# A change to a kernel

A Trainium2 kernel in Tile. Each change is traced through the code before it is run; then its result is given, and at the end why.

## The inputs

From the reference program:

~~~python
D_MODEL = 1024
BATCH = 1
SEQ = 1024
DEPTH = 2
CTX_LEN = 256
GRID_W = 64
N_MIXERS = 3
MIXER_POOL = 0
MIXER_ATTN = 1
MIXER_RET = 2
POOL_WINDOWS = (2, 4, 8, 16)
POOL_GROUP = D_MODEL // 4
ATTN_HEADS = 8
ATTN_KV_HEADS = 2
ATTN_HEAD_DIM = D_MODEL // ATTN_HEADS
ATTN_GROUP = ATTN_HEADS // ATTN_KV_HEADS
Q_BLOCK = 128
ROPE_THETA = 10000.0
RET_HEADS = 4
RET_DK = D_MODEL // RET_HEADS
RET_DV = 2 * D_MODEL // RET_HEADS
RET_CHUNK = 128
D_FF = 2816
CONV_WIDTH = 3
EPS = 1e-6
kernel_name = 'hybrid_pool_gqa_retention_convffn_dit'
_drawn_inputs = setup_inputs
def setup_inputs(seed: int = 0) -> dict:
    key = jax.random.key(seed)
    ks = jax.random.split(key, 22)
    n_pool, n_attn, n_ret = _layer_counts()
    d = D_MODEL
    def nrm(k, shape):
        return jax.random.normal(k, shape, jnp.float32)
    def w(k, shape, fan_in, gain=1.0):
        return nrm(k, shape) * (gain * fan_in ** -0.5)
    def ones_noise(k, shape):
        return 1.0 + 0.05 * nrm(k, shape)
    decay_base = jnp.asarray(np.log(2.0 ** (5 + np.arange(RET_HEADS)) - 1.0).astype(np.float32))
    return {
        'x': nrm(ks[0], (BATCH, SEQ, d)),
        'c': nrm(ks[1], (BATCH, d)),
        'ctx': nrm(ks[2], (BATCH, CTX_LEN, d)),
        'c_ctx': nrm(ks[3], (d,)),
        'ada_w': w(ks[4], (DEPTH, d, 6 * d), d, 0.5),
        'ada_b': 0.01 * nrm(ks[5], (DEPTH, 6 * d)),
        'norm_w': ones_noise(ks[6], (DEPTH, 2, d)),
        'pool_w': w(ks[7], (n_pool, 4, POOL_GROUP, POOL_GROUP), POOL_GROUP),
        'pool_b': 0.01 * nrm(ks[8], (n_pool, d)),
        'pool_scale': ones_noise(ks[9], (n_pool, d)),
        'attn_w_qkv': w(ks[10], (n_attn, d, (ATTN_HEADS + 2 * ATTN_KV_HEADS) * ATTN_HEAD_DIM), d),
        'attn_q_gain': ones_noise(ks[11], (n_attn, ATTN_HEAD_DIM)),
        'attn_k_gain': ones_noise(ks[12], (n_attn, ATTN_HEAD_DIM)),
        'attn_w_o': w(ks[13], (n_attn, ATTN_HEADS * ATTN_HEAD_DIM, d), ATTN_HEADS * ATTN_HEAD_DIM),
        'ret_w_in': w(ks[14], (n_ret, d, 2 * RET_HEADS * RET_DK + 2 * RET_HEADS * RET_DV), d),
        'ret_decay_logit': decay_base[None, None, :] + 0.1 * nrm(ks[15], (n_ret, 2, RET_HEADS)),
        'ret_gn_w': ones_noise(ks[16], (n_ret, RET_HEADS * RET_DV)),
        'ret_w_out': w(ks[17], (n_ret, RET_HEADS * RET_DV, d), RET_HEADS * RET_DV),
        'ffn_w_up': w(ks[18], (DEPTH, d, 2 * D_FF), d),
        'ffn_conv_w': w(ks[19], (DEPTH, CONV_WIDTH, 2 * D_FF), CONV_WIDTH),
        'ffn_conv_b': 0.01 * nrm(ks[20], (DEPTH, 2 * D_FF)),
        'ffn_w_down': w(ks[21], (DEPTH, D_FF, d), D_FF),
    }
def setup_inputs(seed=0):
    import zlib
    import numpy as np
    out = dict(_drawn_inputs(seed))
    spreads = {}
    factors = {'ctx': 8.0,
     'c_ctx': 3.441,
     'ada_b': 3.839,
     'pool_b': 8.0,
     'pool_scale': 3.914,
     'attn_q_gain': 8.0,
     'attn_k_gain': 8.0,
     'ffn_conv_b': 8.0}
    for name, (base, spread) in spreads.items():
        noise = np.random.default_rng([zlib.crc32(name.encode()), seed]).standard_normal(out[name].shape)
        drawn = base * np.exp(spread * noise) if base else spread * noise
        out[name] = __import__('jax').numpy.asarray(drawn.astype(out[name].dtype))
    for name, factor in factors.items():
        out[name] = (out[name] * factor).astype(out[name].dtype)
    return out
~~~

## The kernel

This version passes the check below. Parts that the changes do not touch are left out, as marked.

~~~python
from contextlib import ExitStack
import numpy as np
import concourse.bass as bass
import concourse.tile as tile
from concourse import mybir
from concourse.masks import make_identity
from concourse._compat import with_exitstack
F32 = mybir.dt.float32
F32R = mybir.dt.float32r
AF = mybir.ActivationFunctionType
ALU = mybir.AluOpType
AX = mybir.AxisListType
PSUM = bass.MemoryType.PSUM
DRAM = bass.MemoryType.DRAM
P = 128
D = 1024
KT = D // P
LAT = 1024
CTX = 256
TOK = LAT + CTX
NT = TOK // P
NLT = LAT // P
DFF = 2816
NJ = DFF // P
# ... lines 25 to 47 left out
def _band_table():
# ... lines 49 to 51 left out
    for g, w in enumerate(WINDOWS):
# ... lines 53 to 63 left out
@with_exitstack
def backbone(ctx: ExitStack, tc: tile.TileContext, io, out: bass.AP):
    nc = tc.nc
    x_in = io["x"].rearrange("b s d -> (b s) d")
    ctx_in = io["ctx"].rearrange("b s d -> (b s) d")
    ada_w = io["ada_w"]
# ... lines 70 to 76 stand in the diff
    cp = ctx.enter_context(tc.tile_pool(name="const", bufs=1))
    pp = ctx.enter_context(tc.tile_pool(name="psum", bufs=1, space=PSUM))
    ident = cp.tile([P, P], F32, name="ident")
    ones = cp.tile([P, 2, 32], F32, name="ones")
    c_t = cp.tile([P, KT, 32], F32, name="c_t")
    cols = cp.tile([P, 160], F32, name="cols")
    conv = [cp.tile([P, 4, 2 * NJ], F32, name=f"conv{l}") for l in range(2)]
# ... lines 84 to 93 left out
    def at(kb, *shape, r=False):
        n, o = int(np.prod(shape)), int(round(kb * 1024))
        key = o, n, r
        if key not in placed:
            placed[key] = nc.alloc_sbuf_tensor_at(
                f"a{o}_{n}{'r' if r else ''}", [P, n], F32R if r else F32, offset=arena0 + o).ap()
        v = placed[key]
        if len(shape) == 2:
            v = v.rearrange("p (a b) -> p a b", b=shape[1])
        elif len(shape) == 3:
            v = v.rearrange("p (a b c) -> p a b c", b=shape[1], c=shape[2])
        return v
    class Ring:
        def __init__(self, items):
            self.items, self.n = list(items), 0
        def __call__(self):
            self.n += 1
            return self.items[(self.n - 1) % len(self.items)]
    def bank(b):
        return psum[:, b * 512 : (b + 1) * 512]
    tm_lat, tm_ctx = at(TM, NLT, D), at(TM + 4 * NLT, NT - NLT, D)
    def tm(i, *cut):
        v = tm_lat[:, i] if i < NLT else tm_ctx[:, i - NLT]
        return v[:, cut[0] : cut[1]] if cut else v
# ... lines 118 to 125 left out
    def split(hi, lo, src, lo_eng=None):
        nc.scalar.copy(hi, src)
        (lo_eng or nc.gpsimd).tensor_tensor(out=lo, in0=src, in1=hi.bitcast(F32), op=ALU.subtract)
    def mm3(ps, lh, ll, rh, rl, first, last, shared=False):
        nc.tensor.matmul(ps, lh, rh, start=first, stop=False, skip_group_check=shared)
        nc.tensor.matmul(ps, lh, rl, start=False, stop=False, skip_group_check=shared)
        nc.tensor.matmul(ps, ll, rh, start=False, stop=last, skip_group_check=shared)
# ... lines 133 to 145 left out
        for fn in fns:
            todo.append((t, len(todo), fn))
    raw = Ring(at(160 + 4 * q, D) for q in range(4))
# ... lines 149 to 174 left out
    def row_mm(ps, src, s, first, groups=range(4)):
# ... lines 176 to 178 left out
    for i in range(NT):
        src = x_in[i * P : (i + 1) * P] if i < NLT else ctx_in[(i - NLT) * P : (i - NLT + 1) * P]
# ... lines 181 to 190 left out
        for dst, src, c in ((gateb, io["ada_b"], 2 * D), (gates, io["pool_scale"], 0), (poolb, io["pool_b"], 0)):
# ... lines 192 to 210 left out
        while loads and loads[0][0] in used:
            loads.pop(0)[1]()
    def queue_ada(n, kb):
        def fn():
# ... lines 215 to 298 left out
    def window(kt, o, n):
# ... lines 300 to 302 left out
        tiles = list(range(o // P, (o + n) // P))
        tiles += [i for i in (tiles[0] - 1, tiles[-1] + 1) if so <= i * P < so + sn]
        parts = []
        for i in tiles:
            first = i * P - w // 2 + 1
# ... lines 308 to 314 left out
        hi, lo = (d[:, o : o + n] for d in dts[kt])
        split(hi, lo, ps[:, 0:n], nc.vector)
    def fold_scale(s, kt):
        g, b = divmod(kt, 2)
        hi, lo, a = pwl[s][0][:, g, b], pwl[s][1][:, g, b], mod[:, 0, 1, s, kt : kt + 1]
# ... lines 320 to 328 left out
        row_parts(x, at(141, 256, r=True), at(142, 256), gate_t)
# ... lines 330 to 333 left out
    def mix(i):
        s = int(i >= NLT)
        ps = pairs()
        for g in range(4):
            for b in range(2):
                hi, lo = (d[:, i * P : (i + 1) * P] for d in dts[2 * g + b])
# ... lines 340 to 368 left out
        row_parts(x, at(129, 256, r=True), at(130, 256), bias_t)
# ... lines 370 to 388 left out
    slots = 2 * (raw_kb + (96, 100, 104, 108)) + 2 * (raw_kb + (104, 108, 112, 116)) + 2 * raw_kb
# ... lines 390 to 444 left out
    h2 = {0: (at(0, KT, 512, r=True), at(16, KT, 512, r=True)),
          512: (at(32, KT, 512, r=True), at(48, KT, 512, r=True)),
          LAT: (at(64, KT, CTX, r=True), at(72, KT, CTX, r=True))}
    hfr = Ring(at(120 + q, CTX) for q in range(4))
    T3 = 0.648
    def hl(kb, *shape):
        n = int(np.prod(shape)) / 256
        return at(kb, *shape, r=True), at(kb + n, *shape, r=True)
    def play(pe, acts):
        acts = sorted(acts, key=lambda a: a[0])
        t = n = 0
        for dur, fn in pe:
            while n < len(acts) and acts[n][0] <= t + 1e-6:
                acts[n][1]()
                n += 1
            fn()
            t += dur
        for _, fn in acts[n:]:
# ... lines 463 to 468 stand in the diff
    w_up0 = io["ffn_w_up"][0].rearrange("(k p) f -> p k f", p=P)
    feat0 = {0: at(176, KT, 512), 512: at(192, KT, 512)}
    flo0 = {0: at(176, KT, 512, r=True), 512: at(192, KT, 512, r=True)}
    t_f32 = (feat0[0][:, :HK], feat0[512][:, HK:], feat0[512][:, :HK], feat0[0][:, HK:])
    t_sp = [(at(o, HK, 512, r=True), lo) for o, lo in
            zip((136, 104, 144, 96), (flo0[0][:, :HK], flo0[512][:, HK:], flo0[512][:, :HK], flo0[0][:, HK:]))]
# ... lines 475 to 485 stand in the diff
    cs_early = at(112, LAT), at(116, LAT)
    wr0 = {}
    def w0_load(j):
        for part in range(2):
            wr0[j, part] = at(raw_kb[2 * (j % 2) + part], KT, P)
            c = part * DFF + j * P
            nc.sync.dma_start(wr0[j, part], w_up0[:, :, c : c + P])
    def w0_make(j, op):
        g, v = wr0[j, 0], wr0[j, 1]
        a11, a12, a21, a22 = g[:, :HK], g[:, HK:], v[:, :HK], v[:, HK:]
        def tt(o, x, y, f):
            nc.gpsimd.tensor_tensor(out=o, in0=x, in1=y, op=f)
        src = {"a11": a11, "a12": a12, "a21": a21, "a22": a22, "s1": sfa, "s2": sfb, "s3": sfa, "s4": sfb}[op]
        if op == "s2":
            tt(sfa, a21, a22, ALU.add)
            tt(sfb, sfa, a11, ALU.subtract)
        elif op == "s3":
            tt(sfa, a11, a21, ALU.subtract)
        elif op == "s4":
            tt(sfb, a12, sfb, ALU.subtract)
        split(*place[j, op], src)
    STEP = {1: "a11", 2: "a12", 3: "s4", 4: "a22", 5: "s1", 6: "s2", 7: "s3", "Ga": "a11", "Gb": "a12", "Va": "a21", "Vb": "a22"}
# ... lines 508 to 514 left out
    def step0(j, p):
        wh, wl = place[j, STEP[p]]
# ... lines 517 to 523 left out
        def mm(k):
            mm3(ps, wh[:, k], wl[:, k], xhi[:, k], xlo[:, k], first and not k, last_ and k == HK - 1, True)
        return [(T3 * n / 512, lambda k=k: mm(k)) for k in range(HK)]
    def plain0(j, half, o):
        ps = bank(((0, 4), (2, 6))[j][half] + o // 512)
        def mm(k):
            wh, wl = place[j, PLAIN[2 * half + k // HK]]
            mm3(ps, wh[:, k % HK], wl[:, k % HK], h2[o][0][:, k], h2[o][1][:, k], not k, k == KT - 1)
        return [(T3, lambda k=k: mm(k)) for k in range(KT)]
    def plus(out_, ps, other):
        nc.vector.tensor_tensor(out=out_, in0=ps, in1=other, op=ALU.add)
    def conv_ops(l, j, half, dst, src, n):
# ... lines 536 to 538 left out
        def tap(t):
            d = t - 1
            lo, hi = max(0, -d), min(n, n - d)
# ... lines 542 to 576 left out
    def queue_up(j):
        for p in range(2):
            def fn(p=p):
# ... lines 580 to 596 left out
    for _, _, fn in sorted(todo, key=lambda e: e[:2]):
        fn()
    def turn_h2(o, kt, pt):
# ... lines 600 to 605 left out
        hi, lo = (h[:, kt] for h in h2[o])
# ... lines 607 to 618 left out
    def t0_subs(q):
        b11, b21 = feat0[0][:, q], feat0[0][:, HK + q]
        b12, b22 = feat0[512][:, q], feat0[512][:, HK + q]
# ... lines 622 to 632 left out
    pe, end, use = turns[:3], {}, {}
    rest = turns[3:]
    def put(items, j=None, p=None, every=0, also=()):
# ... lines 636 to 660 left out
    for half in range(2):
        put(plain0(0, half, 512))
    end0 = span(pe) + 0.05
    for half in range(2):
# ... lines 665 to 669 left out
    order += [(last, p) for p in (1, 6, 2, "Ga", "Gb", 5, 7, "Va", "Vb", 3, 4)]
    for j, p in order:
        put(step0(j, p), j, p)
    acts = [(1, lambda: rstd_of(4, NLT))] + [(2, lambda i=i: norm2(i, i > 5)) for i in range(4, NLT)]
    acts += [(t_man, lambda: ctx.enter_context(tc.manual_schedule()))]
    acts += [(t_lat + 0.01 * q, lambda q=q: t0_subs(q)) for q in range(HK)]
    acts += [(t_lat + 2 + n, lambda m=m: t0_hi(m)) for n, m in enumerate((1, 0, 2, 3))]
    acts += [(t_lat + 6 + n, lambda m=m: t0_lo(m)) for n, m in enumerate((1, 0, 2, 3))]
    for j, t in ((0, end0), (1, end1)):
        acts += ctx_acts(j, end[j, "Gb"], end[j, "Vb"]) + lat_acts(j, t - 0.7 + 1.3 * j, t - 0.7, t + 4 + 6 * j, 3.8 + 4.5 * j)
    acts += [(t_raw + 0.1 * n, lambda op=op: w0_make(1, op)) for n, op in enumerate(PLAIN)]
    t_made = 0
    for j in range(2, NJ):
        if j < last:
            acts.append((max(t_made, use[j, "a11"][0] - 9) + 0.01, lambda j=j: w0_load(j + 1)))
        for n, op in enumerate(OPS):
            old = [e for e in use if place[e] is place[j, op] and e[0] < j]
            t = max([use[e][1] for e in old] + [use[j, op][0] - 9, t_made + 0.02, end0 + (5 if n > 1 else 0) if j == 2 else 0])
            t_made = t
            acts.append((t, lambda j=j, op=op: w0_make(j, op)))
# ... lines 690 to 749 stand in the diff
    ada_list = [(u, k) for u in range(6) for k in range(KT)]
    ADA0 = 3 * KT
    small = Ring((None,))
    def acc_of(u, s):
        return accs[2 * u + s if u < 2 else 0 if u == 2 else 4]
    def ada_row1(n):
        return arow[n >= ADA0][n % 2]
    def ada_load(n):
        u, k = ada_list[n]
        nc.sync.dma_start(ada_row1(n), ada_w[1, k * P : (k + 1) * P, u * D : (u + 1) * D])
    def ada_op(n):
        u, k = ada_list[n]
        streams = 2 if u < 2 else 1
        def op(s):
            acc, cc, wt = acc_of(u, s), c_t[:, k, s : s + 1], ada_row1(n)
            if n < ADA0 and k == 0:
                nc.vector.tensor_scalar(out=acc, in0=wt, scalar1=cc, scalar2=None, op0=ALU.mult)
            elif n < ADA0:
                nc.vector.scalar_tensor_tensor(out=acc, in0=wt, scalar=cc, in1=acc, op0=ALU.mult, op1=ALU.add)
# ... lines 769 to 775 left out
    def ada_reduce(u):
        streams = 2 if u < 2 else 1
        av = [acc_of(u, s) for s in range(streams)]
        row = av[0][:, 0:256] if u < 3 else at(136, 256)
        bias = adab[1][:, u * 8 : u * 8 + 8].rearrange("p (j b) -> p b j", b=2)
        def add_up():
            ps = small()[:, 0:256]
            for s, acc in enumerate(av):
                for j in range(4):
                    nc.tensor.matmul(
                        ps[32 * j : 32 * j + 32], ones[:, s], acc[:, j * 256 : (j + 1) * 256],
                        start=s == 0, stop=s == streams - 1, tile_position=(0, 32 * j))
            nc.vector.tensor_copy(row, ps)
        def turn():
            ptv = turned_rows(row, small())
            for s in range(streams):
                nc.vector.tensor_tensor(out=mod[:, 1, u, s].rearrange("p (j b) -> p b j", b=2), in0=ptv[:, :, :, s],
                                        in1=bias, op=ALU.add)
            if u in (1, 4):
                scale_cols(1, u // 3, streams)
        r = [add_up, turn]
        if u in rows:
            r.append(lambda: to_row(mod[:, 1, u, 0], 1, rows[u], small(), av[0][:, 256 : 256 + P] if u < 3 else at(147, P)))
        return r
# ... lines 800 to 812 left out
    def wq_load(cg, q):
        wt = (wq_raw if cg == 2 else raw)().rearrange("p (k f) -> p k f", k=2)
        nc.sync.dma_start(wt, w_qkv[:, 2 * q : 2 * q + 2, cg * 512 : (cg + 1) * 512])
        wraws[cg, q] = wt
    def wq_split(cg, q, eng=None):
        hi, lo = (w[:, 2 * q : 2 * q + 2] for w in wq[cg])
        split(hi, lo, wraws.pop((cg, q)), eng)
# ... lines 820 to 822 left out
        nc.scalar.activation(xh, tm(i), AF.Square, accum_out=st[:, 0, i : i + 1])
# ... lines 824 to 826 left out
        nc.scalar.activation(xh, tm(i), AF.Copy, scale=st[:, 2, i : i + 1])
    def turn_half(i, l, sub, hf, xh, f, pt, on_act=False):
# ... lines 829 to 831 left out
        for q in range(4):
# ... lines 833 to 837 left out
            else:
                nc.vector.tensor_scalar(out=o, in0=pt[:, q * P : (q + 1) * P], scalar1=sc, scalar2=sh,
                                        op0=ALU.mult, op1=ALU.add)
    def turn_tile(i, l, sub, xh, f, hi, lo, banks, on_act=False):
        for hf in range(2):
            turn_half(i, l, sub, hf, xh, f, banks(), on_act)
        split(hi, lo, f.rearrange("p (k t) -> p k t", k=KT))
    def prep_a(i):
        if i < NLT:
            nc.sync.dma_start(x2_d[i * P : (i + 1) * P], tm(i))
        norm_a(i, xh_)
    def rope_in(i):
        nc.sync.dma_start(css[i % 2].rearrange("p a b -> p (a b)"), io["rope"][i * P : (i + 1) * P])
    def prep_s(i):
        norm_b(i, xh_)
    def prep_b(i, hf, pt, on_act=False):
        turn_half(i, 1, 0, hf, xh_, xf_, pt, on_act)
        if hf:
# ... lines 856 to 862 stand in the diff
        qk = qks[i % 2]
        ps = []
        def mm(k):
            if not k:
                ps.append(mmb() if bank_ is None else bank_)
            mm3(ps[0], hh[:, k], hlo[:, k], wh[:, k], wl[:, k], k == 0, k == KT - 1)
        def evac():
            if cg < 2:
                nc.scalar.copy(qk[:, 4 * cg : 4 * cg + 4].rearrange("p h d -> p (h d)"), ps[0])
            else:
                nc.scalar.copy(qk[:, HEADS:NH].rearrange("p h d -> p (h d)"), ps[0][:, 0:256])
                nc.scalar.copy(vlat[:, i] if i < NLT else vc[:, i - NLT], ps[0][:, 256:512])
        return [(T3, lambda k=k: mm(k)) for k in range(KT)] + [(0, evac)]
    def shape_qk(i, which, part):
        lat = i < NLT
# ... lines 878 to 880 left out
        qv, tmp = qk[:, h0:h1], (qtmp7 if i == NLT - 1 and which == "q" else qtmp)[:, h0:h1]
# ... lines 882 to 897 left out
    def rope_ops(i, which):
# ... lines 899 to 910 left out
        def sines():
            eng.tensor_tensor(out=tv[:, 0], in0=x1b, in1=sinv, op=ALU.mult)
            dve.tensor_tensor(out=tv[:, 1], in0=x2b, in1=sinv, op=ALU.mult)
        def step(x, y, op):
            return lambda: dve.tensor_tensor(out=x, in0=x, in1=y, op=op)
        return [sines, step(x2b, cosv, ALU.mult), step(x1b, cosv, ALU.mult),
                step(x1b, tv[:, 1], ALU.subtract), step(x2b, tv[:, 0], ALU.add)]
    def turn_q(i, banks, halves=(0, 1)):
        for hf in halves:
# ... lines 920 to 922 left out
            nc.scalar.copy(tm(i, hf * 512, (hf + 1) * 512), pt)
    def turn_k(i, pt=None):
        pt = tp() if pt is None else pt
        for q in range(KVH):
            nc.tensor.transpose(pt[:, q * P : (q + 1) * P], qks[i % 2][:, HEADS + q], ident)
        kv_ = pt[:, 0 : KVH * P].rearrange("p (h t) -> p h t", h=KVH)
        split(kth[:, :, i * P : (i + 1) * P], ktl[:, :, i * P : (i + 1) * P], kv_, nc.vector)
    nc.vector.tensor_scalar(out=gain[:, 0], in0=gain[:, 0], scalar1=HD ** -0.5, scalar2=None, op0=ALU.mult)
# ... lines 931 to 1000 stand in the diff
        if i > 1:
            body += [(0.9, lambda i=i: turn_q(i - 2, tp))]
        if i == 0:
            body.insert(5, (0.2, lambda: turn_k(8)))
        if i == 1:
            body.insert(5, (0.2, lambda: turn_k(0)))
        body += prep_items(i + 1, tp) + project(i, 0)
        if i == 0:
            body += [(0.2, lambda: turn_k(9))]
        body += project(i, 1)
        acts += [(base + 16, lambda i=i: rope_in(i + 1))]
        acts += shape_acts(i, "k", base + (7.5 if i else 5.45), base + 9.5, base + 10)
        if i + 2 < NLT:
            acts += [(base + 7.2, lambda i=i: prep_a(i + 2)), (base + 10.5, lambda i=i: prep_s(i + 2))]
        end = base + span(body)
        acts += shape_acts(i, "q", *(end + 0.1, end + 1.5, end + (13 if i < NLT - 2 else 14)))
# ... lines 1017 to 1034 left out
    def score(u, h):
# ... lines 1036 to 1038 left out
        parts = ((0, 512), (512, 512), (1024, 256)) if par == 0 else ((256, 512), (768, 512), (0, 256))
# ... lines 1040 to 1106 left out
    NTOT = NU * NT
    small.items = ptb.items
# ... lines 1109 to 1115 left out
    slots = [n for n in range(NT, NTOT) if n % NT in (4, 8)]
# ... lines 1117 to 1122 left out
        for m, fn in enumerate(sums):
# ... lines 1124 to 1128 left out
    side.update((n, lambda k=k: v_split(k, nc.vector)) for n, k in ((2, 4), (3, 6)))
# ... lines 1130 to 1154 left out
        for fn in extra.get(n, ()):
# ... lines 1156 to 1162 left out
    mmb = Ring(bank(b) for b in (0, 1, 2, 3))
    tp = Ring(bank(b) for b in (4, 5, 6, 7))
# ... lines 1165 to 1174 left out
    def turn3(i):
# ... lines 1176 to 1178 left out
        hi, lo = (h[:, :, (i % 4) * P : (i % 4 + 1) * P] for h in h3[i // 4 * 512])
# ... lines 1180 to 1185 left out
    HK = KT // 2
    g_d = [dram.tile([P, LAT], F32, name=f"g_d{j}") for j in range(NJ)]
    sg_d = [dram.tile([2, P, LAT], F32, name=f"sg_d{f}") for f in range(NJ // 2)]
    tw_d = [dram.tile([2, P, D], F32, name=f"tw_d{f}") for f in range(NJ // 2)]
# ... lines 1190 to 1218 left out
    def w_sums(j):
        g, v = wraw[j, 0], wraw[j, 1]
        sf = sf_of(j)
        a11, a12, a21, a22 = g[:, :HK], g[:, HK:], v[:, :HK], v[:, HK:]
# ... lines 1223 to 1227 left out
        (hi, lo), src = (gate_of(j), wraw[j, 0]) if which == 5 else (
            sums_of(j)[which], sf_of(j)[which] if which < 4 else wraw[j, 1][:, HK:])
# ... lines 1230 to 1239 left out
    def product(j, p):
        gw = gate_of(j)
        wh, wl = {1: tuple(w[:, :HK] for w in gw), 2: tuple(w[:, HK:] for w in gw), 3: sums_of(j)[3],
                  4: sums_of(j)[4], 5: sums_of(j)[0], 6: sums_of(j)[1], 7: sums_of(j)[2]}[p]
        xhi, xlo = xs[p]
        ps, first = bank(banks_of(j)[p]), p in (1, 6, 3, 7)
        def mm(k):
            mm3(ps, wh[:, k], wl[:, k], xhi[:, k], xlo[:, k], first and not k, k == HK - 1, True)
        return [(T3, lambda k=k: mm(k)) for k in range(HK)]
    def plain(half, o):
        wh, wl = (gate_early[0], value_early)[half]
# ... lines 1251 to 1253 left out
    def plus(out_, ps, other):
        nc.vector.tensor_tensor(out=out_, in0=ps, in1=other, op=ALU.add)
    def up_acts(j, end):
# ... lines 1257 to 1259 left out
        def ident(half):
            f = half * NJ + j
            src = psum[:, b[1] * 512 : (b[1] + 2) * 512] if half == 0 else psum[:, 4 * 512 : 6 * 512]
            nc.scalar.activation(cs1[half], src, AF.Identity, scale=cv[:, 1, f : f + 1], bias=cv[:, 3, f : f + 1])
        def tap(half, t):
# ... lines 1265 to 1267 left out
            lo, hi = max(0, -d), min(LAT, LAT - d)
# ... lines 1269 to 1280 left out
        if not j:
            fns, t = [fn for _, fn in conv_of(0, 0, 0)], end[0, "value"]
# ... lines 1283 to 1295 left out
    def t_op(m, part, eng):
        q = slice(0, 3) if part == 0 else slice(3, 4)
        view = [t.rearrange("p k (q t) -> p q k t", t=P)[:, q] for t in tfs]
        b11, b12 = feat[:, 0:4, :HK][:, q], feat[:, 4:8, :HK][:, q]
        b21, b22 = feat[:, 0:4, HK:][:, q], feat[:, 4:8, HK:][:, q]
# ... lines 1301 to 1330 left out
    for fn in w_sums(1)[2:]:
# ... lines 1332 to 1334 left out
    end = {}
    pe = plain(0, 0) + product(1, 1)
    pe.insert(10, (0.9, lambda: turn3(NLT - 1)))
    end[1, 1] = span(pe)
    pe += plain(1, 0)
    pe += product(1, 2)
    end[1, 2] = span(pe)
# ... lines 1342 to 1347 left out
        end[j, p] = span(pe)
    acts = [(2, lambda: w_split(1, 1)), (4, lambda: t_op(0, 0, nc.vector)), (8, lambda: w_split(1, 2))]
# ... lines 1350 to 1354 left out
    acts += [(19 + 0.1 * n, lambda m=m, q=q: t_hi(m, q)) for n, (m, q) in enumerate(((2, 0), (2, 1), (3, 0), (3, 1)))]
    acts += [(end[1, 6] + 0.1, lambda: t_lo(2, nc.vector)), (end[1, 6] + 0.2, lambda: t_lo(3, nc.vector))]
    for j in range(NJ):
        acts += up_acts(j, end)
    for j in range(2, NJ):
        t = end[j - 2, 4]
        acts += [(t + 0.1, lambda j=j: w_load(j + 1))] if j + 1 < NJ else []
        if j < 4:
            for q in range(4):
                acts.append((t + (5.05 + 0.6 * (q - 2) if j == 2 and q > 1 else 0.3 + 0.01 * q), lambda j=j, q=q: w_sums(j)[q]()))
            for q, which in enumerate((5, 1, 0, 2, 3, 4)):
                if j > 2 or q:
                    acts.append((t + 4.4 + 0.6 * q, lambda j=j, which=which: w_split(j, which)))
        else:
            hi, lo = ([lambda j=j, w=w, h=h: split_parts(j, w)[h]() for w in range(6)] for h in range(2))
            sums = [lambda j=j, q=q: w_sums(j)[q]() for q in range(4)]
            tg, tn = end[j - 1, 6] + 0.3, end[j, 1]
            acts += [(t - 1.4, hi[5]), (t - 0.5, lo[5]), (t + 0.06, hi[4]), (t + 0.07, lo[4]),
# ... lines 1373 to 1421 stand in the diff
    g_sp = Ring(hl(o, HC) for o in (20, 100, 136, 196, 56, 60, 36))
    p1_s, u2_s, u3_s = at(0, 4, HC), at(8, 4, HC), at(112, 4, HC)
    x_in3, stage = Ring(at(64 + 2 * q, HC) for q in range(8)), Ring(at(80 + 2 * q, HC) for q in range(8))
    dn_raw, dn = {}, {}
    def dn_load(n):
        if n < len(seq):
            p, f = seq[n]
            w, u = wd_raw(), g_raw()
            nc.sync.dma_start(w, W_AT[p](f))
            nc.sync.dma_start(u, G_AT[p](f))
            dn_raw[n] = w, u
    def dn_split(n):
        if n < len(seq):
            w, u = dn_raw.pop(n)
            ws, gs = wd_sp(), g_sp()
            split(*gs, u, nc.vector)
            split(*ws, w)
            dn[n] = ws, gs
    def dn_mm(n, a):
        (wh, wl), (gh, gl) = dn[n]
# ... lines 1442 to 1450 left out
    def dn_out(a, half, row, other=None):
        i = 4 * row + a
        ps, o, g2 = bank(BANKS[{(0, 0): 2, (1, 1): 5, (1, 0): 4}[row, half]][a]), stage(), g2r[:, half * HC : (half + 1) * HC]
# ... lines 1454 to 1474 left out
    AHEAD, TAIL = 3, 4
# ... lines 1476 to 1511 left out
def kernel(**inputs):
# ... lines 1513 to 1518 left out
    arrays, io = {}, {}
    for name, a in given.items():
        arrays[f"in_{name}_dram"] = a
        io[name] = nc.dram_tensor(f"in_{name}_dram", a.shape, mybir.dt.from_np(a.dtype), kind="ExternalInput").ap()
# ... lines 1523 to 1527 left out
~~~

## The check

Each version is built for the chip and then run in the instruction-level simulator with its race detector on. The run must end, and the outputs must be finite and agree with the reference within bounds. A version can fail by a data race, a semaphore race, a deadlock, NaN or inf, wrong values, a read of memory that it has not written, or a refusal by the build. The simulator fills memory that was never written with NaN and refuses most reads of bytes that still belong to an earlier tile. Tile gives a tile its slot at its first write; tiles of one tag take their slots in the order in which the code first writes them, while other ready work may be reordered; a deadlock over slots is found when the kernel is built.

## Change 1, to the kernel above

~~~diff
--- before.py
+++ after.py
@@ -70,7 +70,9 @@
     dram = ctx.enter_context(tc.tile_pool(name="dram", bufs=1, space=DRAM))
     x1_d = dram.tile([TOK, D], F32, name="x1_d")
     x2_d = dram.tile([LAT, D], F32, name="x2_d")
-    g0_d = dram.tile([NJ, P, TOK], F32, name="g0_d")
+    g0_d = [dram.tile([P, TOK], F32, name=f"g0_d{j}") for j in range(NJ)]
+    sg0_d = [dram.tile([2, P, LAT], F32, name=f"sg0_d{f}") for f in range(NJ // 2)]
+    tw0_d = [dram.tile([2, P, D], F32, name=f"tw0_d{f}") for f in range(NJ // 2)]
     row_d = dram.tile([4, D], F32, name="row_d")
     nc.alloc_sbuf_tensor("arena", [P, HEAP * 256], F32)
     arena0 = nc.sbuf_base - HEAP * 1024
@@ -463,6 +465,25 @@
             fn()
     def span(pe):
         return sum(d for d, _ in pe)
+    NH2, HC = NJ // 2, 512
+    def tt2(o, x, y, op):
+        return lambda: nc.vector.tensor_tensor(out=o, in0=x, in1=y, op=op)
+    def sums_load(src, dst):
+        nc.sync.dma_start(dst.rearrange("p a b -> p (a b)"), src)
+    def kept(dst, wa, wb):
+        return [lambda q=q, w=w: nc.sync.dma_start(dst[q], w.rearrange("p a b -> p (a b)")) for q, w in enumerate((wa, wb))]
+    def units_sums(dst, wa, wb, swap=False):
+        (a11, a21), (a12, a22) = ((w[:, swap], w[:, 1 - swap]) for w in (wa, wb))
+        return [tt2(a22, a21, a22, ALU.add), tt2(a21, a11, a21, ALU.subtract), tt2(a11, a22, a11, ALU.subtract),
+                tt2(a12, a12, a11, ALU.subtract)], kept(dst, wa, wb)
+    def weights_sums(dst, wa, wb):
+        b11, b12, b21, b22 = wa[:, 0], wa[:, 1], wb[:, 0], wb[:, 1]
+        return [tt2(b11, b12, b11, ALU.subtract), tt2(b12, b22, b12, ALU.subtract), tt2(b22, b22, b11, ALU.subtract),
+                tt2(b21, b21, b22, ALU.subtract)], kept(dst, wa, wb)
+    def side_sums(w_dn, g_d, tw_d, sg_d, swap):
+        r = [([w_dn[f], w_dn[f + NH2]], lambda wa, wb, f=f: weights_sums(tw_d[f], wa, wb)) for f in range(NH2)]
+        u = [([g_d[f][:, 0:LAT], g_d[f + NH2][:, 0:LAT]], lambda wa, wb, f=f: units_sums(sg_d[f], wa, wb, swap)) for f in range(NH2)]
+        return r[:-1] + u + r[-1:]
     HK = KT // 2
     last = NJ - 1
     co = LAT
@@ -475,11 +496,12 @@
     def half_of(o, q):
         return tuple(h[:, q * HK : (q + 1) * HK] for h in h2[o])
     x0 = {1: half_of(0, 0), 2: half_of(0, 1), 3: half_of(512, 1), 5: t_sp[0], 6: t_sp[1], 7: t_sp[2], 4: t_sp[3]}
-    slots = [(at(o, HK, P, r=True), at(o + 2, HK, P, r=True)) for o in (152, 156, 208, 212, 80, 84, 88, 92, 120, 124, 112, 116)]
+    slots = [(at(o, HK, P, r=True), at(o + 2, HK, P, r=True)) for o in (152, 156, 80, 84, 88, 92, 120, 124, 208, 212)]
+    sum0 = at(112, 2, HC), at(116, 2, HC)
     PLAIN = ("a11", "a12", "a21", "a22")
     OPS = ("a11", "s2", "a12", "s1", "s3", "s4", "a21", "a22")
     place = {(j, op): slots[4 * j + n] for j in range(2) for n, op in enumerate(PLAIN)}
-    place.update({(j, op): slots[(8 * (j - 1) + n) % 12] for j in range(2, NJ) for n, op in enumerate(OPS)})
+    place.update({(j, op): slots[(8 * (j - 2) + n) % 10] for j in range(2, NJ) for n, op in enumerate(OPS)})
     sfa, sfb = at(128, HK, P), at(130, HK, P)
     s1c0, vsum0, rsum0 = [at(52, 512), at(132, 512)], at(48, 512), at(50, 512)
     cs0, csc = (at(32, LAT), at(36, LAT)), (at(134, CTX), at(135, CTX))
@@ -690,60 +712,92 @@
         made_at = {**(made_at if j > 2 else {}), j: t_made}
     for j in range(2, NJ):
         acts += up0_acts(j, end)
-    GROUPS0 = ((8, 9, 0, 1), (2, 3, 4), (5, 6, 7))
-    BANKS0 = {8: (0, 1), 9: (6, 7), 0: (2, 3), 1: (4, 5), 2: (0, 1), 3: (6, 7), 4: (2, 3), 5: (4, 5), 6: (0, 1), 7: (6, 7)}
-    seq0 = [(g, f) for g in range(len(GROUPS0)) for f in range(NJ)]
-    wd0 = Ring((at(a, D, r=True), at(b, D, r=True)) for a, b in ((80, 84), (88, 92), (124, 112), (116, 132)))
-    g0_raw = Ring(at(o, 512) for o in (108, 110, 144, 146))
-    g0_sp = Ring(hl(o, 512) for o in (120, 137, 64, 68))
-    x0_in = Ring(at(o, D) for o in (76, 128))
+    w_dn0 = io["ffn_w_down"][0].rearrange("(f p) c -> f p c", p=P)
+    sums0 = side_sums(w_dn0, g0_d, tw0_d, sg0_d, True)
+    def sums0_acts(n, t_load, t_make, gap, t_keep):
+        rows_, make = sums0[n]
+        fns, stores = make(*sum0)
+        r = [(t_load + 0.01 * q, lambda r=r, w=w: sums_load(r, w)) for q, (r, w) in enumerate(zip(rows_, sum0))]
+        return r + [(t_make + gap * m, fn) for m, fn in enumerate(fns)] + [(t_keep + 0.1 * q, fn) for q, fn in enumerate(stores)]
+    for j in range(3, NJ):
+        acts += sums0_acts(j - 3, end[j - 1, 7] + 0.1, end[j, 6] + 0.15, 0.01, end[j, 6] + 7)
+    PRODUCTS = (1, 6, 2, 7, 5, 4, 3)
+    BX, BY = (0, 1, 6, 7), (2, 3, 4, 5)
+    BANKS0 = {p: BY if p in (1, 2, 5, 3) else BX for p in PRODUCTS}
+    seq0 = [("ctx", f) for f in range(NJ)] + [(p, f) for p in PRODUCTS for f in range(NH2)]
+    def units_at(g_d, sg_d, first):
+        h = [slice(o, o + HC) for o in (first, HC - first)]
+        k = [slice(HC * (q ^ (first > 0)), HC * (q ^ (first > 0)) + HC) for q in range(2)]
+        return {1: lambda f: g_d[f][:, h[0]], 2: lambda f: g_d[f + NH2][:, h[0]], 4: lambda f: g_d[f + NH2][:, h[1]],
+                6: lambda f: sg_d[f][0][:, k[0]], 7: lambda f: sg_d[f][0][:, k[1]],
+                3: lambda f: sg_d[f][1][:, k[0]], 5: lambda f: sg_d[f][1][:, k[1]]}
+    def weights_at(w_dn, tw_d):
+        a, b = slice(0, HC), slice(HC, D)
+        return {1: lambda f: w_dn[f][:, a], 2: lambda f: w_dn[f + NH2][:, a], 3: lambda f: w_dn[f + NH2][:, b],
+                5: lambda f: tw_d[f][0][:, a], 7: lambda f: tw_d[f][0][:, b],
+                4: lambda f: tw_d[f][1][:, a], 6: lambda f: tw_d[f][1][:, b]}
+    G0_AT, W0_AT = units_at(g0_d, sg0_d, HC), weights_at(w_dn0, tw0_d)
+    wdc = Ring((at(a, D, r=True), at(b, D, r=True)) for a, b in ((152, 156), (80, 84), (88, 92), (120, 124)))
+    gdc_raw = Ring(at(108 + q, CTX) for q in range(4))
+    gdc = Ring(hl(136 + 2 * q, CTX) for q in range(4))
+    wgd0 = Ring((hl(a, HC), hl(b, HC)) for a, b in ((64, 68), (112, 116), (88, 92), (120, 124), (80, 84)))
+    x0_in, t0_out = Ring(at(o, HC) for o in (76, 78, 128, 130)), Ring(at(o, HC) for o in (142, 144))
     g2rows = [at(72, D), at(56, D)]
-    dw_raw, dg_raw, d0 = {}, {}, {}
-    def d0_wload(n):
+    d0_raw, d0 = {}, {}
+    def d0_load(n, parts=(0, 1)):
         if n < len(seq0):
-            dw_raw[n] = raw()
-            nc.sync.dma_start(dw_raw[n], io["ffn_w_down"][0, seq0[n][1] * P : (seq0[n][1] + 1) * P])
-    def d0_gload(n):
-        if n < len(seq0):
-            g, f = seq0[n]
-            tiles = GROUPS0[g]
-            dg_raw[n] = g0_raw()[:, 0 : len(tiles) * P]
-            a = 0
-            while a < len(tiles):
-                m = 1
-                while a + m < len(tiles) and tiles[a + m] == tiles[a] + m:
-                    m += 1
-                nc.sync.dma_start(dg_raw[n][:, a * P : (a + m) * P], g0_d[f][:, tiles[a] * P : (tiles[a] + m) * P])
-                a += m
+            p, f = seq0[n]
+            ctx_ = p == "ctx"
+            if 0 in parts:
+                r = raw()
+                d0_raw[n] = [r, None] if ctx_ else [r[:, 0:HC], r[:, HC:D]]
+                nc.sync.dma_start(d0_raw[n][0], w_dn0[f] if ctx_ else W0_AT[p](f))
+            if 1 in parts:
+                if ctx_:
+                    d0_raw[n][1] = gdc_raw()
+                nc.sync.dma_start(d0_raw[n][1], g0_d[f][:, LAT:TOK] if ctx_ else G0_AT[p](f))
     def d0_split(n):
         if n < len(seq0):
-            w, u = dw_raw.pop(n), dg_raw.pop(n)
-            ws, gs = wd0(), tuple(x[:, 0 : u.shape[1]] for x in g0_sp())
+            w, u = d0_raw.pop(n)
+            ws, gs = (wdc(), gdc()) if seq0[n][0] == "ctx" else wgd0()
             split(*gs, u, nc.vector)
             split(*ws, w)
             d0[n] = ws, gs
     def d0_next(n):
         d0_split(n)
-        d0_wload(n + 4)
-        d0_gload(n + 4)
-    def d0_items(n, a):
-        g, f = seq0[n]
-        i = GROUPS0[g][a]
-        def mm(half):
+        d0_load(n + 4)
+    def d0_item(n, a):
+        p, f = seq0[n]
+        def mm():
             (wh, wl), (gh, gl) = d0[n]
-            c = half * 512
-            mm3(bank(BANKS0[i][half]), gh[:, a * P : (a + 1) * P], gl[:, a * P : (a + 1) * P], wh[:, c : c + 512],
-                wl[:, c : c + 512], f == 0, f == last)
-        return [(T3, lambda half=half: mm(half)) for half in range(2)]
+            if p == "ctx":
+                t, c = a // 2 * P, a % 2 * HC
+                mm3(bank(BX[a]), gh[:, t : t + P], gl[:, t : t + P], wh[:, c : c + HC], wl[:, c : c + HC], f == 0, f == last, True)
+            else:
+                mm3(bank(BANKS0[p][a]), gh[:, a * P : (a + 1) * P], gl[:, a * P : (a + 1) * P], wh, wl,
+                    p in (1, 6, 5) and f == 0, f == NH2 - 1, True)
+        return (T3, mm)
     xin0 = {}
-    def x0_get(i):
-        xin0[i] = x0_in()
-        nc.sync.dma_start(xin0[i], x1_d[i * P : (i + 1) * P])
-    def d0_out(i, half):
-        c = half * 512
-        v = tm(i, c, c + 512)
-        nc.vector.tensor_tensor(out=v, in0=bank(BANKS0[i][half]), in1=g2rows[int(i >= NLT)][:, c : c + 512], op=ALU.mult)
-        nc.vector.tensor_tensor(out=v, in0=v, in1=xin0[i][:, c : c + 512], op=ALU.add)
+    def x0_get(i, half):
+        xin0[i, half] = x0_in()
+        nc.sync.dma_start(xin0[i, half], x1_d[i * P : (i + 1) * P, half * HC : (half + 1) * HC])
+    def cut0(i, half):
+        return tm(i, half * HC, (half + 1) * HC), g2rows[int(i >= NLT)][:, half * HC : (half + 1) * HC]
+    def d0_out(i, half, b, add=False):
+        v, g2 = cut0(i, half)
+        if add:
+            nc.vector.tensor_tensor(out=v, in0=bank(b), in1=v, op=ALU.add)
+        nc.vector.tensor_tensor(out=v, in0=v if add else bank(b), in1=g2, op=ALU.mult)
+        nc.vector.tensor_tensor(out=v, in0=v, in1=xin0[i, half], op=ALU.add)
+    def u20_out(i):
+        v, g2 = cut0(i, 1)
+        nc.vector.tensor_tensor(out=v, in0=v, in1=g2, op=ALU.mult)
+        nc.vector.tensor_tensor(out=v, in0=v, in1=xin0[i, 1], op=ALU.add)
+    def last0_out(a):
+        v, g2 = cut0(4 + a, 1)
+        o = t0_out()
+        nc.vector.tensor_tensor(out=o, in0=bank(BANKS0[3][a]), in1=g2, op=ALU.mult)
+        nc.vector.tensor_tensor(out=v, in0=v, in1=o, op=ALU.add)
     rows = {2: 2, 5: 3}
     accs = [at(32 + 4 * s, D) for s in range(4)] + [at(92, D)]
     arow = [[at(o + 4 * q, D) for q in range(2)] for o in (48, 84)]
@@ -856,7 +910,7 @@
             split(*h1s[i % 2], xf_.rearrange("p (k t) -> p k t", k=KT), None if i else nc.vector)
     def prep_items(i, banks, on_act=False):
         return [(0.45, lambda hf=hf: prep_b(i, hf, banks(), on_act)) for hf in range(2)]
-    mmb = Ring(bank(b) for b in (4, 0, 1, 2, 3))
+    mmb = Ring(bank(b) for b in (2, 3, 4, 0, 1))
     def project(i, cg, bank_=None):
         hh, hlo = h1s[i % 2]
         wh, wl = wq[cg]
@@ -931,70 +985,77 @@
     def shape_acts(i, which, *times):
         return [(t, lambda p=p: shape_qk(i, which, p)) for p, t in enumerate(times[: 3 if i < NLT else 2])]
     base = span(pe)
-    acts += [(made_at[last - 1] + 0.01 + 0.01 * n, lambda n=n: d0_wload(n)) for n in range(2)]
-    acts += [(made_at[last] + 0.01 + 0.01 * n, lambda n=n: d0_wload(n)) for n in (2, 3)]
-    acts += [(end[last, 6] + 0.01 * n, lambda n=n: d0_gload(n)) for n in range(2)]
-    acts += [(end[last, 7] + 0.01 * n, lambda n=n: d0_gload(n)) for n in (2, 3)]
+    acts += [(made_at[last - 1 + n // 2] + 0.01 + 0.01 * n, lambda n=n: d0_load(n, (0,))) for n in range(4)]
+    acts += [(end[last, 6 + n // 2] + 0.01 * n, lambda n=n: d0_load(n, (1,))) for n in range(4)]
     t = max(end[last, 7] + 0.1, made_at[last] + 0.1)
     acts += [(t + 1.5 * n, lambda n=n: d0_next(n)) for n in range(2)]
     raw.n = 0
     acts += [(base + 0.3, lambda: row_in(g2rows[1], 1)), (base + 0.2, lambda: row_in(g2rows[0], 0))]
     acts += [(base + 8 + q, lambda q=q: ada_load(q)) for q in range(2)]
-    outs0 = [i for tiles in GROUPS0 for i in tiles]
-    acts += [(base + 60 + n, lambda i=i: x0_get(i)) for n, i in enumerate(outs0[:2])]
     ada_ops = {u: [op for n, e in enumerate(ada_list) if e[0] == u for op in ada_op(n)] for u in range(6)}
-    starts = {}
-    def out_acts(i, t):
-        n = outs0.index(i)
-        r = [(t + 0.05 + 0.01 * half, lambda half=half: d0_out(i, half)) for half in range(2)]
-        return r + ([(t + 0.08, lambda: x0_get(outs0[n + 2]))] if n + 2 < NT else [])
-    t23 = Ring((bank(2), bank(3)))
-    tp = Ring(bank(b) for b in (5, 6, 7))
-    for g, tiles in enumerate(GROUPS0):
-        m, n0 = len(tiles), g * NJ
-        end_f = NJ - (4 if g == 2 else 2)
-        starts[g] = span(pe)
-        for f in range(end_f):
-            n = n0 + f
-            acts.append((span(pe) + 2.7 * (n == 1), lambda n=n: d0_next(n + 2)))
-            if g == 2 and f == end_f - 1:
-                acts.append((span(pe) + 0.01, lambda n=n: d0_next(n + 3)))
-            if n == 0:
-                continue
-            for a in range(m):
-                for q in ((0, 1) if n == 1 else (n,)):
-                    pe += d0_items(q, a)
-        if g == 2:
-            tail = span(pe)
-            acts.append((tail, lambda: d0_next(n0 + NJ - 1)))
-            pe += prep_items(8, t23)
-            p82, p92 = project(8, 2, bank(2)), project(9, 2, bank(3))
-            between = [p82 + prep_items(9, t23), p92 + prep_items(0, t23), []]
-        else:
-            for f in range(end_f, NJ):
-                acts.append((span(pe) + 1.4 * (f - end_f), lambda n=n0 + f: d0_next(n + 2)))
-        for a, i in enumerate(tiles):
-            for f in range(end_f, NJ):
-                pe += d0_items(n0 + f, a)
-            acts += out_acts(i, span(pe))
-            if g == 2:
-                pe += between[a]
-    ta, tb, tc_ = starts[0], starts[1], starts[2]
+    t01 = Ring((bank(0), bank(1)))
+    tp = Ring(bank(b) for b in (6, 7, 5))
+    TAIL, ahead_, ndone = 4, 2, {}
+    tail_n = len(seq0) - TAIL
+    for n, (p, f) in enumerate(seq0[:tail_n]):
+        t = span(pe)
+        acts.append((t + 2.7 * (n == 1), lambda k=n + ahead_: d0_next(k)))
+        if n in (NJ - 1, tail_n - 3):
+            acts.append((t + 1.3, lambda k=n + ahead_ + 1: d0_next(k)))
+            ahead_ += 1
+        if n == tail_n - 2:
+            pe += prep_items(8, t01)
+        if n == 1:
+            pe += [d0_item(q, a) for a2 in range(2) for q in range(2) for a in (2 * a2, 2 * a2 + 1)]
+        elif n:
+            pe += [d0_item(n, a) for a in range(4)]
+        if f == (last if p == "ctx" else NH2 - 1):
+            ndone[p] = span(pe)
+    pe += prep_items(9, t01)
+    tail = span(pe)
+    between = [project(8, 2, bank(6)) + prep_items(0, t01), project(9, 2, bank(7)), [], []]
+    for a in range(4):
+        pe += [d0_item(n, a) for n in range(tail_n, len(seq0))]
+        acts.append((span(pe) + 0.05, lambda a=a: last0_out(a)))
+        pe += between[a]
+    for q in range(4):
+        i, half = 8 + q // 2, q % 2
+        acts += [(ndone["ctx"] - 8, lambda i=i, half=half: x0_get(i, half)),
+                 (ndone["ctx"] + 0.05 + 2.6 * q, lambda i=i, half=half, b=BX[q]: d0_out(i, half, b))]
+    for a in range(4):
+        lo, hi, d = a, 4 + a, 2.6 * a + 0.05
+        acts += [
+            (ndone[1] + 0.05, lambda a=a, lo=lo: nc.scalar.copy(tm(lo, 0, HC), bank(BANKS0[1][a]))),
+            (ndone[6] + d, lambda a=a, lo=lo, hi=hi: plus(tm(hi, HC, D), bank(BANKS0[6][a]), tm(lo, 0, HC))),
+            (ndone[2] - 8, lambda hi=hi: x0_get(hi, 0)),
+            (ndone[2] + d, lambda a=a, hi=hi: d0_out(hi, 0, BANKS0[2][a])),
+            (ndone[7] + d, lambda a=a, lo=lo: plus(tm(lo, HC, D), bank(BANKS0[7][a]), tm(lo, 0, HC))),
+            (ndone[2] + 14, lambda hi=hi: x0_get(hi, 1)),
+            (ndone[2] + 18.5 + d / 2, lambda hi=hi: u20_out(hi)),
+            (ndone[5] - 8, lambda lo=lo: x0_get(lo, 1)),
+            (ndone[5] + d, lambda a=a, lo=lo: d0_out(lo, 1, BANKS0[5][a], True)),
+            (ndone[4] - 8, lambda lo=lo: x0_get(lo, 0)),
+            (ndone[4] + 0.05 + 1.9 * a, lambda a=a, lo=lo: d0_out(lo, 0, BANKS0[4][a], True)),
+        ]
+    for n in range(3):
+        t = base + 2 + 15 * n
+        acts += sums0_acts(NJ - 3 + n, t, t + 5, 1.3, t + 11)
+    acts += [(base + 8 + 4.4 * n, op) for n, op in enumerate(op for u in range(2) for op in ada_ops[u])]
+    acts += [(ndone[7] + 3 + 5.5 * n, op) for n, op in enumerate(ada_ops[2])]
     small.n = 0
-    acts += [(ta + 8 + 4.5 * n, op) for n, op in enumerate(op for u in range(3) for op in ada_ops[u])]
-    acts += [(tb + 3, lambda: setattr(small, "items", [bank(4), bank(5)]))]
-    acts += [(tc_ + 3, lambda: setattr(small, "items", [bank(2), bank(3)]))]
-    for u, t in enumerate((tb + 12, tb + 60, tc_ + 10)):
-        acts += [(t + 9 * n, fn) for n, fn in enumerate(ada_reduce(u))]
-    acts += [(tc_ + 5 + 0.1 * q, lambda q=q: wq_load(2, q)) for q in range(4)]
-    acts += [(tc_ + 18 + 10 * q, lambda q=q: wq_split(2, q)) for q in range(4)]
-    acts += [(tail - 7, lambda: prep_a(8)), (tail - 3.5, lambda: prep_s(8)), (tail + 1.2, lambda: prep_a(9)), (tail + 4, lambda: prep_s(9)),
-             (tail + 12.5, lambda: prep_a(0)), (tail + 15, lambda: prep_s(0)), (tail + 24, lambda: prep_a(1)), (tail + 27, lambda: prep_s(1))]
-    acts += [(tail + 1 + 0.1 * q, lambda q=q: wq_load(0, q)) for q in range(4)]
-    acts += [(tail + 7 + 4 * q, lambda q=q: (wq_split(0, q), wq_load(1, q))) for q in range(4)]
+    acts += [(ndone[2] + 10.5, lambda: setattr(small, "items", [bank(2), bank(3)]))]
+    acts += [(ndone[4] + 2, lambda: setattr(small, "items", [bank(0), bank(1)]))]
+    for u, t in enumerate((ndone[2] + 11, ndone[2] + 13, ndone[4] + 9)):
+        acts += [(t + 4.5 * n, fn) for n, fn in enumerate(ada_reduce(u))]
+    acts += [(ndone[5] + 2 + 0.1 * q, lambda q=q: wq_load(2, q)) for q in range(4)]
+    acts += [(ndone[5] + 14.5 + 8 * q, lambda q=q: wq_split(2, q)) for q in range(4)]
+    acts += [(tail - 13, lambda: prep_a(8)), (tail - 10, lambda: prep_s(8)), (tail - 5, lambda: prep_a(9)), (tail - 3, lambda: prep_s(9)),
+             (tail + 1, lambda: prep_a(0)), (tail + 4, lambda: prep_s(0)), (tail + 13, lambda: prep_a(1)), (tail + 17, lambda: prep_s(1))]
+    acts += [(tail + 0.1 * q, lambda q=q: wq_load(0, q)) for q in range(4)]
+    acts += [(tail + 4.5 + 3.6 * q, lambda q=q: (wq_split(0, q), wq_load(1, q))) for q in range(4)]
     base = span(pe)
     acts += [(base + 0.5 + 1.5 * q, lambda q=q: wq_split(1, q, nc.vector if q % 2 else None)) for q in range(4)]
-    acts += shape_acts(8, "k", tail + 13, tail + 15.5, 0) + [(base - 3, lambda: rope_in(0))]
+    acts += shape_acts(8, "k", tail + 9.5, tail + 12, 0) + [(base - 3, lambda: rope_in(0))]
     acts += shape_acts(9, "k", base + 0.3, base + 2, 0)
     for i in range(NLT - 1):
         body = project(i, 2)
@@ -1373,49 +1434,26 @@
                      (tg, sums[0]), (tg + 1.3, hi[0]), (tg + 1.31, sums[1]), (tg + 2.6, hi[1]), (tg + 2.61, lo[0]),
                      (tg + 3.9, lo[1]), (tg + 5.2, sums[2]), (tg + 6.5, sums[3]),
                      (tn + 0.05, hi[2]), (tn + 0.06, hi[3]), (tn + 0.07, lo[2]), (tn + 0.08, lo[3])]
-    NH2, HC = NJ // 2, 512
     w_dn = io["ffn_w_down"][1].rearrange("(f p) c -> f p c", p=P)
     sum_a, sum_b = at(184, 2, HC), at(204, 2, HC)
-    G_AT = {1: lambda f: g_d[f][:, 0:HC], 2: lambda f: g_d[f + NH2][:, 0:HC], 4: lambda f: g_d[f + NH2][:, HC:LAT],
-            3: lambda f: sg_d[f][1][:, 0:HC], 5: lambda f: sg_d[f][1][:, HC:LAT],
-            6: lambda f: sg_d[f][0][:, 0:HC], 7: lambda f: sg_d[f][0][:, HC:LAT]}
-    W_AT = {1: lambda f: w_dn[f][:, 0:HC], 2: lambda f: w_dn[f + NH2][:, 0:HC], 3: lambda f: w_dn[f + NH2][:, HC:D],
-            5: lambda f: tw_d[f][0][:, 0:HC], 7: lambda f: tw_d[f][0][:, HC:D],
-            4: lambda f: tw_d[f][1][:, 0:HC], 6: lambda f: tw_d[f][1][:, HC:D]}
-    def tt2(o, x, y, op):
-        return lambda: nc.vector.tensor_tensor(out=o, in0=x, in1=y, op=op)
-    def sums_load(src, dst):
-        nc.sync.dma_start(dst.rearrange("p a b -> p (a b)"), src)
-    def kept(dst, wa, wb):
-        return [lambda q=q, w=w: nc.sync.dma_start(dst[q], w.rearrange("p a b -> p (a b)")) for q, w in enumerate((wa, wb))]
-    def units_sums(f, wa, wb):
-        a11, a21, a12, a22 = wa[:, 0], wa[:, 1], wb[:, 0], wb[:, 1]
-        return [tt2(a22, a21, a22, ALU.add), tt2(a21, a11, a21, ALU.subtract), tt2(a11, a22, a11, ALU.subtract),
-                tt2(a12, a12, a11, ALU.subtract)], kept(sg_d[f], wa, wb)
-    def weights_sums(f, wa, wb):
-        b11, b12, b21, b22 = wa[:, 0], wa[:, 1], wb[:, 0], wb[:, 1]
-        return [tt2(b11, b12, b11, ALU.subtract), tt2(b12, b22, b12, ALU.subtract), tt2(b22, b22, b11, ALU.subtract),
-                tt2(b21, b21, b22, ALU.subtract)], kept(tw_d[f], wa, wb)
+    G_AT, W_AT = units_at(g_d, sg_d, 0), weights_at(w_dn, tw_d)
     base = span(pe)
-    side_sums = [(w_dn, weights_sums, f) for f in range(NH2 - 1)] + [(g_d, units_sums, f) for f in range(NH2)]
-    side_sums.append((w_dn, weights_sums, NH2 - 1))
+    sums1 = side_sums(w_dn, g_d, tw_d, sg_d, False)
     for j in range(3, NJ):
-        src, make, f = side_sums[j - 3]
-        fns, stores = make(f, sum_a, sum_b)
+        rows_, make = sums1[j - 3]
+        fns, stores = make(sum_a, sum_b)
         t = end[j, 6] + 0.02
-        acts += [(end[j - 1, 7] + 0.1 + 0.01 * q, lambda src=src, f=f, q=q, w=w: sums_load(src[f + q * NH2], w))
-                 for q, w in enumerate((sum_a, sum_b))]
+        acts += [(end[j - 1, 7] + 0.1 + 0.01 * q, lambda r=r, w=w: sums_load(r, w)) for q, (r, w) in enumerate(zip(rows_, (sum_a, sum_b)))]
         acts += [(t + 0.01 * m, fn) for m, fn in enumerate(fns)] + [(t + 3 + 0.1 * q, fn) for q, fn in enumerate(stores)]
     for n, m in enumerate((2, 0, 1)):
-        src, make, f = side_sums[NJ - 3 + m]
+        rows_, make = sums1[NJ - 3 + m]
         wab = [at(o, 2, HC) for o in ((64, 68), (72, 76), (80, 84))[n]]
         t = (base - 4.5, base - 4.4, base + 10)[n]
-        acts += [(t + 0.01 * q, lambda src=src, f=f, q=q, w=wab[q]: sums_load(src[f + q * NH2], w)) for q in range(2)]
-        fns, stores = make(f, *wab)
+        acts += [(t + 0.01 * q, lambda r=r, w=w: sums_load(r, w)) for q, (r, w) in enumerate(zip(rows_, wab))]
+        fns, stores = make(*wab)
         t = base + (8.2, 13.8, 20.2)[n]
         acts += [(t + 1.36 * q, fn) for q, fn in enumerate(fns)] + [(t + 5.5 + 0.1 * q, fn) for q, fn in enumerate(stores)]
-    PRODUCTS = (1, 6, 2, 7, 5, 4, 3)
-    BANKS = {p: (0, 1, 6, 7) if p in (1, 2, 5, 3) else (2, 3, 4, 5) for p in PRODUCTS}
+    BANKS = {p: BX if p in (1, 2, 5, 3) else BY for p in PRODUCTS}
     seq = [(p, f) for p in PRODUCTS for f in range(NH2)]
     wd_raw, g_raw = (Ring(at(o + 2 * q, HC) for q in range(4)) for o in (168, 208))
     wd_sp = Ring(hl(o, HC) for o in (16, 96, 104, 48, 52, 32))
~~~

### Trace

1. The diff in order.
 - DRAM: `g0_d` becomes a list, and `sg0_d` and `tw0_d` are added.
 - Helpers: the sum helpers move up and gain `swap`.
 - Slots: `slots` shrinks from 12 to 10, with 112-119 now `sum0`.
 - Layer-0 down projection: ctx is plain on `BX`, latents take seven products on `BY`/`BX`. New rings are `wdc`, `gdc_raw`, `gdc`, `wgd0`, `x0_in` and `t0_out`.
 - `mmb` is reordered.
 - The schedule is rebuilt with `ndone` and `tail`.
 - Layer 1 uses `units_at`, `weights_at` and `BX`/`BY`.

2. Unit sums with `swap=True`. `w[:, swap]` selects half 1 as a11/a12, and half 0 is a21/a22. In place, wb half 0 becomes S1=a21+a22, wa half 0 becomes S3=a11-a21, wa half 1 becomes S2=S1-a11, and wb half 1 becomes S4=a12-S2. `units_at(...,HC)` gives k[0]=512:1024 and k[1]=0:512. So 6 reads S2, 7 reads S3, 3 reads S4 and 5 reads S1. With first=0 the slices equal the removed `G_AT`. The index is a bool, an int in Python, and `1 - swap` is an int.

3. Weight sums: b11←T1, b12←T3=b22-b12, b22←T2=b22-T1, b21←b21-T2. `weights_at` reads 5:T1, 7:T3, 4:b21-T2, 6:T2, matching the removed `W_AT`.

4. Are the outputs right? P1 starts in BY and is copied to tm(0..3) left. P6 starts in BX, and `plus` puts P6+P1=U2 in tm(4..7) right. P2 adds onto P1 and gives C11 for tiles 4..7. P7 adds onto P6, and with P1 that is U3 in tm(0..3) right. P5 restarts BY, and P5+U3=C22. P4 adds in BX, and P6+P7+P4+P1=C21. P3 adds onto P5, and `last0_out` adds it to the gated U2: C12. Only 1, 6 and 5 carry `start`. The Trainium skill's PSUM page says the first matmul clears the bits of its bank and later ones accumulate where bits are set, and each bank holds one chain here.

5. Are banks drained in trace order? A product lasts 44*0.648=28.5. Ctx leaves BX by ndone+7.85, and P6 starts at +28.5. C11 leaves BY by ndone[2]+7.85, and P5 starts at +28.5. `small` borrows 2 and 3 from ndone[2]+10.5, with reduces at 11, 13, 15.5 and 17.5, inside the gap. C21 leaves BX by ndone[4]+5.75, and banks 0,1 serve `small` from +9 and `t01` from about +13. Each use issues its transpose and evacuation in one function.

6. Start at `base`: the new code first writes banks 0,1, then 6,7 at base+2.6. The removed code wrote the same banks at those times, with 2-5 sooner than now. The last up-projection's drains lie in omitted lines, but no bank is taken earlier.

7. Splits. len(seq0)=99, tail_n=95. n=0 splits 2; n=1 splits 3 at +2.7; n=20 splits 22; n=21 splits 23 and 24, so ahead is 3; n=22 splits 25. n=92 splits 95 and 96; 93 splits 97; 94 splits 98. At n=92 the live set is 92..96, five entries in a five-slot `wgd0`. At 93 it is 93..97. Each `d0_next(n)` pops a raw before loading n+4 in a four-slot ring, so none is overwritten unread.

8. Ring crossing. `wdc` holds 18:(88,92), 19:(120,124), 20:(152,156), 21:(80,84). 23 takes 112-119, 24 takes 88-95 during n=21 after 18, 25 takes 120-127 at n=22 after 19, and 26 takes 80-87 at n=23 after 21. All land after the old reader is traced.

9. First ctx splits against live weights: j=21 has slots (8*19+n)%10=2+n, so a11=80, s2=84, a12=88, s1=92, s3=120, s4=124, a21=208, a22=212. After product 7, `wdc[0]` takes 152-159, which belonged to j=20, and `wdc[1]` takes 80-87, whose a11 and s2 are finished. 88 follows at base and 120 at base+2.7, after s4. `gdc` at 136-143 overlays `x0[5]`, already consumed. `gdc_raw` at 108-111 overlays `x0[6]`, loaded only from `end[last, 6]`.

10. Ten slots for eight ops: for n≥2 the previous owner is (j-1, n-2), for n<2 it is (j-2, n+6). The make time takes `use[e][1]` of that owner. With the printed product order each owner ends before the new op's first use. j=2 now inherits slots of j=0 and j=1. The lines that record `use` for plain steps are omitted, so the early regions 80-95 and 120-127 stay open but are not shown wrong.

11. `sum0`: load at end[j-1,7]+0.1, make at end[j,6]+0.15, store at end[j,6]+7. In the last step end[7]-end[6] is four products, about 10.4, so the store precedes the next load. The middle order is omitted. The three late sets start at base+2, 17 and 32 with the last store at about base+43.1. `wgd0` first touches 112 at about base+54.4. Reuse is therefore ordered.

12. Are DRAM sums written before being read? Unit f, up to f=8, is loaded at end[12+f,7] and needs `g0_d[f+11]` from the preceding step; unit 9 is loaded at base+2, and the last needs `g0_d[21]` at base+17. The store times are in omitted `up0_acts`. `sg0_d[10]` is stored at about base+28 and `tw0_d[10]` at base+43, while P6 f=10 (n=43) loads them past base+90.

13. `x0_in`: four gets per batch, four slots. Batches at ndone[ctx]-8, [2]-8, [2]+14, [5]-8 and [4]-8 each follow the previous drain; the u20 batch ends near ndone[2]+22.5. `t0_out` alternates two slots after the ctx ring is done.

14. Ada: 16 rows in two streams end near base+144.4, and the reduce starts at ndone[2]+11, about base+153. u=2 reuses `accs[0]` from ndone[7]+3, after u=0's turn at ndone[2]+15.5. It ends at +41.5, before ndone[4]+9.

15. Tail: `prep_items(8)` at about tail-7 follows `prep_s(8)` at tail-10 and precedes `prep_a(9)` at tail-5. `prep_s(9)` at tail-3 precedes its turn at tail-0.9. `prep_a(0)` comes after, and its items at about tail+7.8 follow `prep_s(0)`. Live weights 120-127, 80-87, 64-71 and 112-119 are a subset of what the old tail kept live. `project` on 6 and 7 uses drained banks. Bank 5's `last0_out(3)` at base+0.05 comes before `tp` reaches 5, its third entry, and `mmb` starts with drained bank 2.

16. Weighing: algebra, bank reuse, rings and tail order close on printed lines. The riskiest new access is the in-flight reuse of `wgd0` and `wdc`, closed by the `k=n + ahead_` counts. Residual risk is early slot placement and the `g0_d` store time in omitted lines. The forecast is a pass.

Verdict before the run: it passes the check (chance of passing: 77 in 100).

### Result

The version passed the check.

## Why change 1 passed

A near version read memory that it had not written, or went out of bounds:

~~~text
RuntimeError: Attempt to read data for sbuf tensor a106496_2048r_254 (id: 107) accessed memory that's potentially conflicting with
  - a110592_256_1167 (line 100, id: 154)
  - a111616_256_1168 (line 100, id: 155)
~~~

From that version to this one:

~~~diff
--- before.py
+++ after.py
@@ -745,16 +745,16 @@
     g2rows = [at(72, D), at(56, D)]
     d0_raw, d0 = {}, {}
-    def d0_load(n):
+    def d0_load(n, parts=(0, 1)):
         if n < len(seq0):
             p, f = seq0[n]
-            r = raw()
-            if p == "ctx":
-                d0_raw[n] = r, gdc_raw()
-                nc.sync.dma_start(r, w_dn0[f])
-                nc.sync.dma_start(d0_raw[n][1], g0_d[f][:, LAT:TOK])
-            else:
-                d0_raw[n] = r[:, 0:HC], r[:, HC:D]
-                nc.sync.dma_start(d0_raw[n][0], W0_AT[p](f))
-                nc.sync.dma_start(d0_raw[n][1], G0_AT[p](f))
+            ctx_ = p == "ctx"
+            if 0 in parts:
+                r = raw()
+                d0_raw[n] = [r, None] if ctx_ else [r[:, 0:HC], r[:, HC:D]]
+                nc.sync.dma_start(d0_raw[n][0], w_dn0[f] if ctx_ else W0_AT[p](f))
+            if 1 in parts:
+                if ctx_:
+                    d0_raw[n][1] = gdc_raw()
+                nc.sync.dma_start(d0_raw[n][1], g0_d[f][:, LAT:TOK] if ctx_ else G0_AT[p](f))
     def d0_split(n):
         if n < len(seq0):
@@ -986,6 +986,6 @@
         return [(t, lambda p=p: shape_qk(i, which, p)) for p, t in enumerate(times[: 3 if i < NLT else 2])]
     base = span(pe)
-    acts += [(made_at[last - 1] + 0.01 + 0.01 * n, lambda n=n: d0_load(n)) for n in range(2)]
-    acts += [(made_at[last] + 0.01 + 0.01 * n, lambda n=n: d0_load(n)) for n in (2, 3)]
+    acts += [(made_at[last - 1 + n // 2] + 0.01 + 0.01 * n, lambda n=n: d0_load(n, (0,))) for n in range(4)]
+    acts += [(end[last, 6 + n // 2] + 0.01 * n, lambda n=n: d0_load(n, (1,))) for n in range(4)]
     t = max(end[last, 7] + 0.1, made_at[last] + 0.1)
     acts += [(t + 1.5 * n, lambda n=n: d0_next(n)) for n in range(2)]
~~~

The version holds because the ctx gate loads wait for the last reader of the bytes they overwrite. `gdc_raw = Ring(at(108 + q, CTX) ...)` lies inside the high part of `x0[6]`, which is `t_sp[1]`, `at(104, HK, 512, r=True)`. That tensor is 2048 floats from byte 106496, so it covers 104 to 112 KiB, and product 6 of every j from 2 on reads it.

The near version issued the weight and gate loads of n = 0 and 1 together at `made_at[last - 1]`. The message names exactly that overlap: a read of `a106496_2048r` against `a110592_256` and `a111616_256`, which are 108 and 109 KiB, the first two `gdc_raw` entries. The reading product is likely a product 6 traced after those loads; the message does not name it. The refusal of such a read is the message's rule; the overlap comes from the code.

This version splits `d0_load`. Part 0, into `raw`, keeps the early time. Part 1 is put at `end[last, 6 + n // 2]`: entries 0 and 1 follow the last product 6, entries 2 and 3 follow product 7. The removed kernel also reused 108 to 111, in `g0_raw`, and was protected by its load time, through `d0_gload` at `end[last, 6]`.

The trace in hindsight. The forecast was right, and step 9 reached the real risk: "`gdc_raw` at 108-111 overlays `x0[6]`, loaded only from `end[last, 6]`". Step 16 ranked the `wgd0` and `wdc` reuse higher and cited `k=n + ahead_`, a sound count but not the near version's fault.

Step 11 says "end[7]-end[6] is four products". In the printed order for `last` five entries lie there: 2, "Ga", "Gb", 5 and 7. The 10.4 follows if the two G entries are 256 wide, and that line is left out.

Steps 6, 10, 11 and 12 rested partly on omitted drains, `use` records, middle order and `g0_d` stores. The pass settles these for the simulator; a chip run is not run.

To carry over. When loads for the next phase are moved ahead into hand-placed SBUF, compare each destination's byte range with the whole extent of every operand still to be read, and time each part of a load by its own destination's last reader.
